# A change to a kernel

A Trainium2 kernel in raw Bass. Each change is traced through the code before it is run; then its result is given, and at the end why.

## The inputs

From the reference program:

~~~python
D_MODEL = 1024
BATCH = 1
SEQ = 256
DEPTH = 1
CHUNK = 64
D_POOL = D_MODEL // 2
POOL_WINDOWS = (2, 4, 8, 16)
POOL_GROUPS = len(POOL_WINDOWS)
POOL_GROUP_DIM = D_POOL // POOL_GROUPS
D_CONV = D_MODEL // 2
CONV_WIDTH = 3
D_IN = D_POOL + 3 * D_CONV + 2 * D_MODEL
N_KEYS = 128
N_EXPERTS = N_KEYS * N_KEYS
PEER_HEADS = 8
PEER_QUERY_DIM = 256
PEER_HALF = PEER_QUERY_DIM // 2
PEER_TOPK = 16
PEER_TOKEN_BLOCK = 128
RMS_EPS = 1e-6
HEAD_DIM = 64
MIX_WIDTH = D_MODEL
RWKV_WIDTH = MIX_WIDTH // 2
MOBA_WIDTH = MIX_WIDTH - RWKV_WIDTH
RWKV_HEADS = RWKV_WIDTH // HEAD_DIM
MOBA_HEADS = MOBA_WIDTH // HEAD_DIM
DECAY_LORA = max(32, int(round(1.8 * D_MODEL ** 0.5 / 32)) * 32)
AAA_LORA = max(32, int(round(1.8 * D_MODEL ** 0.5 / 32)) * 32)
GATE_LORA = max(32, int(round(0.6 * D_MODEL ** 0.8 / 32)) * 32)
RWKV_LN_EPS = 64e-5
RWKV_PROJ = 3 * RWKV_WIDTH + DECAY_LORA + AAA_LORA + GATE_LORA
MOBA_PROJ = 3 * MOBA_WIDTH
IN_COLS = RWKV_PROJ + MOBA_PROJ
TOP_K = 4
def setup_inputs(seed=0):
    out = dict(first_inputs(seed))
    for name, value in second_inputs(seed + 1).items():
        if name != "x":
            out[name + "_2"] = value
    return out
def setup_inputs(seed=0):
    import zlib
    import numpy as np
    out = dict(_drawn_inputs(seed))
    spreads = {}
    factors = {'pool_scale': 2.718,
     'norm1_g_2': 3.817,
     'rwkv_w_up_2': 8.0,
     'rwkv_k_k_2': 36.216,
     'rwkv_k_a_2': 3.604,
     'rwkv_ln_g_2': 38.848,
     'rwkv_ln_b_2': 64.0,
     'q_norm_g_2': 6.982,
     'k_norm_g_2': 7.706,
     'b_router_2': 45.304,
     'b_gate_up_2': 64.0,
     'b_down_2': 190.288,
     'norm2_g_2': 8.0}
    for name, (base, spread) in spreads.items():
        noise = np.random.default_rng([zlib.crc32(name.encode()), seed]).standard_normal(out[name].shape)
        drawn = base * np.exp(spread * noise) if base else spread * noise
        out[name] = __import__('jax').numpy.asarray(drawn.astype(out[name].dtype))
    for name, factor in factors.items():
        out[name] = (out[name] * factor).astype(out[name].dtype)
    return out
~~~

## The kernel

This version passes the check below. Parts that the changes do not touch are left out, as marked.

~~~python
from contextlib import ExitStack
import numpy as np
import concourse.bass as bass
from concourse import mybir
F32 = mybir.dt.float32
U32 = mybir.dt.uint32
I32 = mybir.dt.int32
ALU = mybir.AluOpType
ACT = mybir.ActivationFunctionType
AX_X = mybir.AxisListType.X
P = 128
D = 1024
T = 256
TT = T // P
KD = D // P
CW = 256
CHUNK = KD * CW
SLOTS = 12
D_IN = 4096
POOL_G = 4
HEADS = 8
HP = 2 * HEADS
# ... lines 23 to 29 stand in the diff
W2 = 512
RW = 1824
MB = 1536
NH = 8
HD = 64
CL = 32
NC = T // CL
LN_EPS = 64e-5
NE = 32
TOPE = 4
CAP = 64
PASSES = T // CAP
FF = 1024
LIMIT = 7.0
ALPHA = 1.702
NEG = -1.0e30
LOWEST = -3.0e38
# ... lines 47 to 52 stand in the diff
N_Q = 2048 // CW
N_KEYS = 1
N_ADA = 6 * D // CW
N_MB = MB // CW
N_RW = -(-RW // CW)
# ... lines 58 to 79 left out
COLS = {}
_at = 0
for _name, _n in (("g_mix", 8), ("pool_scale", 4), ("conv_w", 12), ("norm1_g", 8), ("mu", 16), ("w0", 4),
                  ("a0", 4), ("k_k", 4), ("k_a", 4), ("r_k", 4), ("ln_g", 4), ("ln_b", 4), ("q_g", 1),
                  ("k_g", 1), ("norm2_g", 8), ("c", 8)):
    COLS[_name] = (_at, _n)
    _at += _n
# ... lines 87 to 93 stand in the diff
        def sem(name):
            return ctx.enter_context(nc.semaphore(name))
        ring = sb("ring", [P, SLOTS, CHUNK])
        xres = sb("xres", [P, TT, D])
        gates = sb("gates", [P, 2, D])
# ... lines 99 to 102 left out
        ident = sb("ident", [P, P])
        ones = sb("ones", [P, P])
        headblk = sb("headblk", [P, P])
        mask_st = sb("mask_st", [P, 2, P])
        mask_ts = sb("mask_ts", [P, P])
        before = sb("before", [P, P])
# ... lines 109 to 117 left out
        psum = ctx.enter_context(nc.psum_tensor("psum", [P, 8, 512], F32))
        def area(at, *dims, parts=P):
            n = int(np.prod(dims))
            assert at + n <= AR, (at, dims)
            v = arena[0:parts, at:at + n]
# ... lines 123 to 127 left out
        def col(name, i=0):
            at, n = COLS[name]
            assert i < n
            return cols[:, at + i:at + i + 1]
        xn = area(0, TT, D)
        hT = area(2048, KD, T)
# ... lines 134 to 189 left out
        r_, k_, v_ = ps[:, 0:4, :], ps[:, 4:8, :], ps[:, 8:12, :]
# ... lines 191 to 197 left out
        ar = area(15104, 4, 2, T)
        bt = area(17152, 4, T)
        kt_ = area(18176, 4, T)
        bon = area(19200, 4, T)
        restart = area(3072, T)
        nak = area(0, NH, 2, P)
# ... lines 204 to 208 left out
        tok = area(7168, 4, W2)
        rbk = area(11008, NH, 2, P)
# ... lines 211 to 213 left out
        states = [area(9216 + 256 * i, 4, HD) for i in range(3)]
# ... lines 215 to 230 left out
        sct = area(9728, TT, P)
        oh = area(9984, TT, CAP)
        ohw = area(10112, TT, 2 * CAP)
# ... lines 234 to 256 left out
        chunk_done = sem("chunk_done")
        vec_step = sem("vec_step")
# ... lines 259 to 261 left out
        turned = [sem(f"turned{i}") for i in range(4)]
        hT_ready = [sem(f"hT_ready{i}") for i in range(4)]
# ... lines 264 to 320 left out
        tok_mm = sem("tok_mm")
        tok_ready = sem("tok_ready")
        gram_mm = sem("gram_mm")
        gram_out = sem("gram_out")
# ... lines 325 to 335 left out
        q2_out = sem("q2_out")
        yp_mm = sem("yp_mm")
        yp_out = sem("yp_out")
        fg_mm = sem("fg_mm")
        fg_out = sem("fg_out")
        st_mm = sem("st_mm")
        st_out = sem("st_out")
        ys_mm = sem("ys_mm")
        ys_out = sem("ys_out")
# ... lines 345 to 355 left out
        ohw_ready = sem("ohw_ready")
# ... lines 357 to 372 left out
        ye_ready = sem("ye_ready")
        sct_mm = sem("sct_mm")
        sct_ready = sem("sct_ready")
# ... lines 376 to 392 left out
        def _(sp):
# ... lines 394 to 406 left out
            def experts(p):
                with sp.Fori(0, NE) as e:
                    for j in range(E_CHUNKS):
                        n = C_MOE + j
                        sp.wait_ge(chunk_done, e * E_CHUNKS + (p * (NE * E_CHUNKS) + (n - SLOTS + 1)))
                        if j < GU_CHUNKS:
                            src = w_gate_up[e, j * P:(j + 1) * P, :]
                            dst = slot(n)
                        else:
                            q = j - GU_CHUNKS
                            src = w_down[e, q * 2 * P:(q + 1) * 2 * P, :].rearrange("(k p) c -> p k c", p=P)
                            dst = slot(n).rearrange("p (k c) -> p k c", k=2)
                        sp.dma_start(dst, src).then_inc(landed[n % SLOTS], 16)
# ... lines 420 to 426 left out
        def _(pool):
# ... lines 428 to 464 left out
            pool.sem_inc(consts, 1)
            def gather(table, tt, first):
                with pool.Fori(0, HEADS) as i:
                    for q in range(TOPK // GATHER_SLOTS):
                        at = q * GATHER_SLOTS
                        pool.wait_ge(idx_ready, i + (tt * HEADS + 1))
                        pool.sem_inc(free_seen, 1)
                        pool.tensor_copy(st_i[:, at:at + GATHER_SLOTS],
                                         peer_i[:, tt, bass.ds(i * TOPK + at, GATHER_SLOTS)]).then_inc(staged, 1)
                        pool.wait_ge(staged, i * (TOPK // GATHER_SLOTS) + (first // GATHER_SLOTS + q + 1))
                        for k in range(GATHER_SLOTS):
                            if k == 5:
                                pool.wait_ge(s_mm, TT * HP // 4)
                            pool.wait_ge(row_used, i * TOPK + (first + at + k + 1))
                            pool.sem_inc(free_seen, 1)
# ... lines 480 to 485 left out
            at = made[0]
# ... lines 487 to 491 left out
            for sc, m in ((sc0, dist0), (sc1, dist1)):
                for par in range(2):
                    for c in range(4):
                        pool.tensor_scalar(sc[:, 4 * par + c, :], m, 2.0 ** -(2 * c + par + 1), None,
# ... lines 496 to 499 left out
        def _(act):
            act.dma_start(mats[:], matsd).then_inc(loaded_p, 16)
            act.dma_start(brow_r[:], rowsd[:, 2 * D:2 * D + NE].to_broadcast([P, NE])).then_inc(loaded_p, 16)
# ... lines 503 to 507 left out
            def tile_turned(n, dst, tt, banks, scale=None, bias=None):
                for j in range(2):
                    act.wait_ge(turned[n], 2 * tt + j + 1)
                    ts = slice(tt * P, (tt + 1) * P)
                    src = psum[:, banks[j], :].rearrange("p (a t) -> p a t", a=4)
                    if scale is None:
                        act.copy(dst[:, 4 * j:4 * j + 4, ts], src).then_inc(hT_ready[n], 4)
                    else:
                        for i in range(4):
# ... lines 517 to 538 stand in the diff
                if n < 2:
                    act.copy(u_pad[:, 2 * n:2 * n + 2, 16:16 + T], src).then_inc(z_out, 1)
                elif n < 8:
                    act.copy(zT[:, 2 * n - 4:2 * n - 2, :], src).then_inc(z_out, 1)
                else:
                    act.activation(zT[:, 2 * n - 4:2 * n - 2, :], src, ACT.Sigmoid).then_inc(z_out, 1)
            act.wait_ge(group_mm, 1)
            for g in range(POOL_G):
                act.activation(aT[:, g, :], psum[:, 6 + g // 2, (g % 2) * T:(g % 2) * T + T], ACT.Copy,
                               scale=col("pool_scale", g)).then_inc(a_ready, 1)
            act.wait_ge(m_ready, KD)
            act.activation(modcols[:, 0, :], cols[:, COLS["c"][0]:COLS["c"][0] + KD], ACT.Sigmoid).then_inc(cb_sig, 1)
            act.dma_start(gffn, rowsd[:, 0:D].to_broadcast([P, D])).then_inc(loaded_rows, 16)
            act.dma_start(brow[0:97:32, :], badad).then_inc(loaded_rows, 16)
# ... lines 553 to 555 left out
            def scores_kept(n):
                act.wait_ge(s_mm, n + 1)
                act.copy(S[:, n // 4, 4 * (n % 4):4 * (n % 4) + 4, :],
                         psum[:, S_BANK[n % 4], :].rearrange("p (a c) -> p a c", a=4)).then_inc(s_out, 1)
            for n in range(TT * HEADS // PAIR):
# ... lines 561 to 563 left out
                else:
                    act.wait_ge(chunk_done, C_Q + 2 * m + 2)
                act.copy(qT[:, m, :, :], psum[:, 2 + m, :].rearrange("p (a t) -> p a t", a=4)).then_inc(part_out, 1)
# ... lines 567 to 572 left out
            def mod_chunk(n):
                act.wait_ge(chunk_done, C_ADA + n + 1)
                part, at = n // 4, (n % 4) * CW
                src = psum[:, 4 + n % 2, 0:CW]
                if part in (2, 5):
                    act.copy(gates[:, part // 3, at:at + CW], src).then_inc(ada_out, 1)
                else:
                    w = part if part < 2 else part - 1
                    act.copy(mrow[0:1, n % 2, :], src[0:1]).then_inc(ada_out, 1)
                    m = sum(1 for x in range(n) if x // 4 not in (2, 5))
                    act.wait_ge(mcol_mm, m + 1)
                    act.copy(modcols[:, w, 2 * (n % 4):2 * (n % 4) + 2], psum[:, 6, 0:2]).then_inc(mcol_out, 1)
# ... lines 585 to 613 left out
            act.dma_start(gfin, rowsd[:, D:2 * D].to_broadcast([P, D])).then_inc(loaded_rows, 16)
# ... lines 615 to 624 left out
            def late(n):
                act.wait_ge(chunk_done, C_MB + n + 1)
# ... lines 627 to 630 left out
            def turned_weights(i):
                act.wait_ge(pr_mm, i + 1)
                src = psum[:, PR_BANK[i], :]
                if i < 2:
                    act.copy(prT[:, 4 * i:4 * i + 4, 0, :], src.rearrange("p (a t) -> p a t", a=4)).then_inc(prT_ready, 1)
# ... lines 636 to 644 left out
            for b in range(4):
                act.wait_ge(msum_mm, b + 1)
                act.activation(mrs[:, 2 * b:2 * b + 2, :], psum[:, (6, 7, 0, 1)[b], :].rearrange("p (a t) -> p a t", a=2),
                               ACT.Ln, scale=1.0 / HD, bias=stat[:, 6:7]).then_inc(m_norm, 1)
            for i in range(2):
                act.wait_ge(m_norm, 2 * i + 2)
                act.activation(mrs[:, 4 * i:4 * i + 4, :], mrs[:, 4 * i:4 * i + 4, :], ACT.Exp,
                               scale=-0.5).then_inc(m_norm, 1)
# ... lines 653 to 674 left out
            for i, dst, bias in ((0, wd, "w0"), (1, aa, "a0")):
                act.wait_ge(lora_mm, i + 1)
                for c in range(4):
                    src = psum[:, 2 * i + c // 2, (c % 2) * T:(c % 2) * T + T]
                    act.activation(dst[:, c, :], src, ACT.Sigmoid, bias=col(bias, c)).then_inc(sig_out, 1)
# ... lines 680 to 686 left out
            act.activation(t1, t1, ACT.Exp, scale=-0.5).then_inc(knorm_out, 1)
            c = float(np.exp(-0.5))
            act.wait_ge(log_ready, 1)
            act.activation(bt, pc, ACT.Exp, scale=c).then_inc(dec_out, 1)
            act.wait_ge(dec_out, 1)
            act.activation(pc, pc, ACT.Exp, scale=-c).then_inc(dec_out, 1)
            act.activation(wd, wd, ACT.Exp, scale=-c).then_inc(dec_out, 1)
            for tt in range(TT):
                for i in range(0, 4, 2):
                    act.wait_ge(tok_mm, 4 * tt + i + 1)
                    act.copy(tok[:, i, :], psum[:, i, :]).then_inc(tok_ready, 1)
                for lv in range(1, 5):
                    dst = (nts, pw_t)[lv % 2]
                    for q in range(2):
                        act.wait_ge(pt_mm, 8 * tt + 2 * (lv - 1) + q + 1)
                        act.copy(dst[:, 4 * q:4 * q + 4, :],
                                 psum[:, 2 + q, :].rearrange("p (a t) -> p a t", a=4)).then_inc(pt_out, 1)
                act.wait_ge(yp_mm, tt + 1)
                act.copy(yT[:, :, tt * P:(tt + 1) * P],
                         psum[:, 1, :].rearrange("p (a t) -> p a t", a=4)).then_inc(yp_out, 1)
            for b in range(2):
                act.wait_ge(ln_mm, 3 + b)
                act.activation(drs[:, 2 * b:2 * b + 2, :], psum[:, 2 + b, :].rearrange("p (a t) -> p a t", a=2),
                               ACT.Ln, scale=1.0 / HD, bias=stat[:, 7:8]).then_inc(ln_norm, 1)
            act.wait_ge(ln_norm, 2)
            act.activation(drs, drs, ACT.Exp, scale=-0.5).then_inc(ln_norm, 1)
# ... lines 713 to 716 left out
            act.dma_start(bmoe[0:2 * NE], bias_moe.rearrange("r (a c) -> r a c", a=3)).then_inc(loaded_b, 16)
            act.wait_ge(wexp_in, 1)
            act.activation(w4, w4, ACT.Exp).then_inc(wexp_out, 1)
            def front(f):
                act.wait_ge(g_mm, f + 2)
                act.copy(xs, psum[:, 2, :]).then_inc(xs_ready, 1)
            def experts(p):
                front(p * (NE + 1))
                with act.Fori(0, NE) as e:
                    it = p * NE + e
                    f = p * (NE + 1) + e
                    act.wait_ge(gate_ready, it + 1)
                    act.activation(sg, ag, ACT.Sigmoid, scale=ALPHA).then_inc(sg_ready, 1)
# ... lines 730 to 739 stand in the diff
        def _(dve):
            steps = [0]
            def ordered(ins):
                steps[0] += 1
                ins.then_inc(vec_step, 1)
                dve.wait_ge(vec_step, steps[0])
            norms = [0]
            def norm(tt, dst, src):
                norms[0] += 1
                dve.tensor_tensor_reduce(dst, src, src, 1.0 / D, EPS, ALU.mult, ALU.add,
# ... lines 750 to 753 left out
            def scaled(tt, dst, src):
                return dve.tensor_scalar(dst, src, stat[:, 4 + tt:5 + tt], None, ALU.mult)
            dve.sem_inc(row_used, GATHER_SLOTS)
            dve.sem_inc(gu_read, 1)
            dve.sem_inc(acc_done, 1)
# ... lines 759 to 767 left out
            for g in range(POOL_G):
                dve.tensor_scalar(cnt[:, g, :], cnt[:, g, :], float(2 << g), None, ALU.min).then_inc(vec_step, 1)
            steps[0] += POOL_G
            dve.wait_ge(vec_step, steps[0])
# ... lines 772 to 777 left out
            dve.tensor_tensor(pT[:, 0:4:2, :], q_a[:, 0:4:2, 16:], cnt[:, 0:4:2, :], ALU.mult).then_inc(vec_step, 1)
# ... lines 779 to 783 left out
            for t in range(4):
                dve.tensor_scalar(cT[:, t, :], cv[:, t, 0:T], col("conv_w", t), None, ALU.mult).then_inc(vec_step, 1)
            steps[0] += 4
            dve.wait_ge(vec_step, steps[0])
            for w in (1, 2):
                for t in range(4):
                    dve.scalar_tensor_tensor(cT[:, t, :], cv[:, t, w:w + T], col("conv_w", 4 * w + t), cT[:, t, :],
                                             ALU.mult, ALU.add).then_inc(vec_step, 1)
                steps[0] += 4
                dve.wait_ge(vec_step, steps[0])
# ... lines 794 to 796 left out
            for k in range(KD):
# ... lines 798 to 801 left out
                dve.tensor_tensor(ga, ab[:, 0, :], ga, ALU.mult).then_inc(vec_step, 1)
# ... lines 803 to 805 left out
            for tt in range(TT):
                for m in range(N_O1 // 2):
                    if tt == 0:
                        dve.wait_ge(part_mm, m + 1)
                    else:
                        dve.wait_ge(chunk_done, C_O1 + 2 * m + 2)
# ... lines 812 to 820 left out
            at = COLS["c"][0]
# ... lines 822 to 824 left out
            def top16(n, val, ind, of):
                for r in range(2):
                    for i in range(n):
                        dve.max(val(i, r), of(i)).then_inc(vec_step, 1)
                    steps[0] += n
                    dve.wait_ge(vec_step, steps[0])
                    for i in range(n):
                        dve.max_index(ind(i, r), val(i, r), of(i)).then_inc(vec_step, 1)
                    steps[0] += n
                    dve.wait_ge(vec_step, steps[0])
                    if r == 0:
                        for i in range(n):
                            dve.match_replace(of(i), val(i, r), of(i), LOWEST).then_inc(vec_step, 1)
                        steps[0] += n
                        dve.wait_ge(vec_step, steps[0])
# ... lines 840 to 843 left out
            def select_experts(tt, pair):
# ... lines 845 to 850 left out
                at = slice(PAIR * pair * TOPK, PAIR * (pair + 1) * TOPK)
# ... lines 852 to 927 left out
            for i, name in ((0, "norm1_g"), (1, "norm2_g")):
                at, n = COLS[name]
# ... lines 930 to 944 left out
            dve.sem_inc(dots_done, 1)
# ... lines 946 to 959 left out
            for tt, sc in ((0, sc0), (1, sc1)):
                hb = 4 // (tt + 1)
                for b in range(2 * (tt + 1)):
# ... lines 963 to 965 left out
                    dve.scalar_tensor_tensor(s3, src, float(HD) ** -0.5, s3, ALU.mult, ALU.add).then_inc(sc_read, 1)
# ... lines 967 to 982 left out
            def mixed(t):
                n = P if t < 14 else LAST
                at = COLS["mu"][0] + t
                return dve.scalar_tensor_tensor(ps[0:n, t, :], ps[0:n, t, :], cols[0:n, at:at + 1], pt[0:n, t, 1:],
                                                ALU.mult, ALU.add)
            differences(12, 14).then_inc(vec_step, 1)
# ... lines 989 to 997 left out
            for c in range(4):
                dve.tensor_scalar(kk[:, c, :], k_[:, c, :], col("k_k", c), None, ALU.mult).then_inc(vec_step, 1)
            steps[0] += 4
            dve.wait_ge(vec_step, steps[0])
            dve.tensor_tensor(t1, kk, kk, ALU.mult).then_inc(ksq_ready, 1)
            differences(0, 4).then_inc(vec_step, 1)
# ... lines 1004 to 1009 left out
            for c in range(4):
                dve.tensor_tensor_scan(pc[:, c, :], restart, wd[:, c, :], 0.0, ALU.mult, ALU.add).then_inc(vec_step, 1)
            steps[0] += 4
            dve.wait_ge(vec_step, steps[0])
# ... lines 1014 to 1019 left out
            for c in range(4):
                dve.tensor_scalar(t2[:, c, :], aa[:, c, :], -1.0, col("k_a", c), ALU.add, ALU.mult).then_inc(vec_step, 1)
            steps[0] += 4
            dve.wait_ge(vec_step, steps[0])
            ordered(dve.scalar_tensor_tensor(k_, t2, 1.0, k_, ALU.add, ALU.mult))
            for c in range(4):
                dve.scalar_tensor_tensor(t2[:, c, :], r_[:, c, :], col("r_k", c), k_[:, c, :],
# ... lines 1027 to 1031 left out
            ordered(dve.tensor_tensor(kt_, k_, bt, ALU.mult))
            dve.tensor_tensor(bt, bt, aa, ALU.mult).then_inc(vec_step, 1)
            steps[0] += 1
            dve.wait_ge(dec_out, 3)
            dve.tensor_copy(pl, pc[:, :, CL - 1:T:CL]).then_inc(vec_step, 1)
            steps[0] += 1
            dve.scalar_tensor_tensor(ar[:, :, 0, :], kk, -1.0, wd, ALU.mult, ALU.mult).then_inc(vec_step, 1)
            steps[0] += 1
            ordered(dve.tensor_tensor(ar[:, :, 1, :], r_, pc, ALU.mult))
            dve.wait_ge(bon_mm, 1)
            for b in range(2):
                dve.tensor_tensor(bon[:, 2 * b:2 * b + 2, :], psum[:, b, :].rearrange("p (a t) -> p a t", a=2),
                                  v_[:, 2 * b:2 * b + 2, :], ALU.mult).then_inc(tilde, 1)
# ... lines 1045 to 1065 stand in the diff
                                      ALU.mult).then_inc(nt_out, 1)
                dve.wait_ge(vec_step, steps[0])
                dve.tensor_tensor(inv, nak[:, :, 0, :], ident[:].unsqueeze(1).to_broadcast([P, NH, P]),
                                  ALU.add).then_inc(nt_out, 1)
                for lv in range(1, 5):
                    for q in range(2):
                        if lv < 4:
                            dve.wait_ge(ps_mm, 6 * tt + 2 * (lv - 1) + q + 1)
                            dst = pw_s[:, 4 * q:4 * q + 4, :] if lv % 2 else nak[:, 4 * q:4 * q + 4, 0, :]
                            dve.tensor_copy(dst, pair4(q)).then_inc(ps_out, 1)
                    for q in range(2):
                        dve.wait_ge(ix_mm, 8 * tt + 2 * (lv - 1) + q + 1)
                        iv = inv[:, 4 * q:4 * q + 4, :]
                        dve.tensor_tensor(iv, iv, pair4(4 + q), ALU.add).then_inc(ix_out, 1)
                dve.wait_ge(wu_mm, 3 * tt + 1)
                dve.tensor_copy(z2, psum[:, 6, :].rearrange("p (h c) -> p h c", h=NH)).then_inc(wu_out, 1)
                for q in range(2):
                    dve.wait_ge(wu_mm, 3 * tt + q + 2)
                    dve.tensor_copy(nak[:, 4 * q:4 * q + 4, 1, :], pair4((7, 0)[q])).then_inc(wu_out, 1)
                dve.wait_ge(q2_mm, tt + 1)
                dve.tensor_tensor(qt, pair4(0), ar[:, :, 1, tt * P:(tt + 1) * P], ALU.add).then_inc(q2_out, 1)
                ordered(dve.memset(phi, 0.0))
                for c in range(P // CL):
                    dve.wait_ge(fg_mm, 4 * tt + c + 1)
                    f4 = psum[:, 2 + c, 0:T].rearrange("p (a j) -> p a j", a=4)
                    for par in range(2):
                        a, b = HD * par, HD * par + HD
                        dve.tensor_tensor(phi[a:b, c, :, a:b], f4[a:b], ident[a:b, a:b].unsqueeze(1).to_broadcast([HD, 4, HD]),
                                          ALU.add).then_inc(vec_step, 1)
                        steps[0] += 1
                    dve.tensor_copy(gam[:, c, :, :],
                                    psum[:, 2 + c, T:2 * T].rearrange("p (a j) -> p a j", a=4)).then_inc(fg_out, 1)
                for c in range(P // CL):
                    g = tt * (P // CL) + c
                    if g == NC - 1:
                        break
                    nx = states[(g + 1) % 5]
                    dve.wait_ge(st_mm, g + 1)
                    dve.wait_ge(fg_out, 4 * tt + 4)
# ... lines 1105 to 1116 stand in the diff
                s2 = slice(2 * b, 2 * b + 2)
                dve.scalar_tensor_tensor(dn[:, s2, :], psum[:, b, :].rearrange("p (a t) -> p a t", a=2), -1.0 / HD,
                                         yT[:, s2, :], ALU.mult, ALU.add).then_inc(vec_step, 1)
            steps[0] += 2
            dve.wait_ge(vec_step, steps[0])
# ... lines 1122 to 1124 left out
            for c in range(4):
                dve.tensor_scalar(dn[:, c, :], dn[:, c, :], col("ln_g", c), col("ln_b", c), ALU.mult,
                                  ALU.add).then_inc(vec_step, 1)
            steps[0] += 4
            dve.wait_ge(vec_step, steps[0])
            ordered(dve.tensor_tensor(dn, dn, bon, ALU.add))
            dve.tensor_tensor(yT, dn, gg, ALU.mult).then_inc(y_done, 1)
            for tt in range(TT):
                for m in range(N_O2 // 2):
                    if tt == 0:
                        dve.wait_ge(part_mm, 2 + HP // 4 + N_EARLY + m + 1)
                    else:
                        dve.wait_ge(chunk_done, C_O2 + 2 * m + 2)
                    cs = slice(2 * m * CW, 2 * (m + 1) * CW)
# ... lines 1139 to 1144 left out
            ordered(dve.tensor_tensor(lg, psum[:, 5, 0:TT * NE].rearrange("p (a e) -> p a e", a=TT),
                                      brow_r[:].unsqueeze(1).to_broadcast(sh), ALU.add))
# ... lines 1147 to 1159 left out
            dve.sem_inc(picks_ready, 1)
# ... lines 1161 to 1196 left out
            def experts(p):
# ... lines 1198 to 1204 left out
                with dve.Fori(0, NE) as e:
                    it = p * NE + e
                    f = p * (NE + 1) + e
                    front_in(f + 1, e + 1)
                    dve.wait_ge(sct_mm, it + 1)
# ... lines 1210 to 1212 left out
                    ins.then_inc(ohw_ready, 1)
                    dve.wait_ge(gu_mm, it + 1)
# ... lines 1215 to 1217 left out
                    dve.wait_ge(gu_read, it + 2)
                    dve.scalar_tensor_tensor(au, au, 1.0, ag, ALU.add, ALU.mult).then_inc(up_ready, 1)
                    dve.wait_ge(up_ready, it + 1)
                    dve.wait_ge(sg_ready, it + 1)
                    dve.tensor_tensor(ag, au, sg, ALU.mult).then_inc(act_ready, 1)
                    front_out(f + 1)
                    for tt in range(TT):
                        dve.wait_ge(sum_mm, it * TT + (tt + 1))
# ... lines 1226 to 1236 left out
        def _(pe):
# ... lines 1238 to 1328 left out
            for n in range(TT * HEADS // PAIR):
# ... lines 1330 to 1333 left out
                for j in range(2):
                    if tt == 0:
                        chunk(C_Q + 2 * m + j)
                    for c in range(2):
                        at = (2 * j + c) * P
# ... lines 1339 to 1398 left out
            pe.wait_ge(hT_ready[2], KD)
# ... lines 1400 to 1405 left out
            pe.wait_ge(hT_ready[2], 2 * KD)
            pe.wait_ge(part_out, TT * HP // 4 + N_EARLY)
            def late(n):
# ... lines 1409 to 1411 left out
                project(n, 1 if n < N_EARLY else None).then_inc(chunk_done, 1)
            def scores(j):
# ... lines 1414 to 1417 left out
                rows = slice(HD * (b // (tt + 1)), HD * (b // (tt + 1)) + HD)
# ... lines 1419 to 1425 left out
            def turn_weights(j):
# ... lines 1427 to 1433 left out
                for i in range(hb):
                    for kt in range(tt + 1):
                        at = (i * (tt + 1) + kt) * P
# ... lines 1437 to 1480 left out
            for i, rows in ((0, slice(0, 64)), (1, slice(64, 128))):
                for c in range(4):
                    last = pe.matmul(psum[:, 2 * i + c // 2, (c % 2) * T:(c % 2) * T + T],
                                     mats[rows, M_LORA + c * P:M_LORA + (c + 1) * P], ps[rows, 12, :],
# ... lines 1485 to 1497 left out
            pe.wait_ge(rkk_ready, 4)
            pe.wait_ge(sig_out, 4)
            for b in range(2):
                last = pe.matmul(psum[:, b, :], headblk[:], t2[:, 2 * b:2 * b + 2, :].rearrange("p a t -> p (a t)"),
                                 start=True, stop=True)
# ... lines 1503 to 1526 stand in the diff
                    for c in range(4):
                        last = pe.matmul(psum[:, 2 + par, c * P:(c + 1) * P], ar[rows, c, 0, ts], bt[rows, c, ts],
                                         start=True, stop=True)
                last.then_inc(nt_mm, 1)
                pe.wait_ge(nt_out, 3 * tt + 3)
                for lv in range(1, 5):
                    s_src = (lambda h: nak[:, h, 0, :]) if lv % 2 else (lambda h: pw_s[:, h, :])
# ... lines 1534 to 1562 left out
                for h in range(NH):
                    b = (7, 0)[h // 4]
                    at = (h % 4) * P
# ... lines 1566 to 1576 left out
                for par in range(2):
                    for c in range(4):
                        h = 2 * c + par
                        o = psum[HD * par:HD * par + HD, 1, c * P:(c + 1) * P]
                        pe.matmul(o, tok[:, 3, h * HD:(h + 1) * HD], rbk[:, h, 1, :], start=True, stop=False)
                        last = pe.matmul(o, nak[:, h, 1, HD:P], rbk[:, h, 0, :], start=False, stop=True)
                last.then_inc(yp_mm, 1)
                for ch in range(P // CL):
                    rows = slice(CL * ch, CL * ch + CL)
                    for par in range(2):
                        for c in range(4):
                            h = 2 * c + par
                            hs = slice(h * HD, (h + 1) * HD)
                            orow = slice(HD * par, HD * par + HD)
                            pe.matmul(psum[orow, 2 + ch, c * HD:(c + 1) * HD], nak[rows, h, 1, 0:HD], tok[rows, 1, hs],
                                      start=True, stop=True)
                            o = psum[orow, 2 + ch, T + c * HD:T + (c + 1) * HD]
                            pe.matmul(o, tok[rows, 1, hs], nak[rows, h, 1, HD:P], start=True, stop=False)
                            last = pe.matmul(o, tok[rows, 2, hs], tok[rows, 3, hs], start=False, stop=True)
                    last.then_inc(fg_mm, 1)
                for ch in range(P // CL):
                    g = tt * (P // CL) + ch
                    if g == NC - 1:
                        break
                    pe.wait_ge(fg_out, 4 * tt + ch + 1)
                    if g:
                        pe.wait_ge(st_out, g)
                    for c in range(4):
# ... lines 1605 to 1625 stand in the diff
                          start=True, stop=True).then_inc(ln_mm, 1)
            def out_half(tt, n, y, half):
                for k in range(4):
                    last = pe.matmul(psum[:, 4 + 2 * tt + n // 2, (n % 2) * CW:(n % 2 + 1) * CW],
                                     y[:, k, tt * P:(tt + 1) * P], wide(C_O2 + n)[:, 4 * half + k, :],
# ... lines 1631 to 1648 left out
            for n in range(N_O2):
                out_half(1, n, yT, 0).then_inc(chunk_done, 1)
            for tt in range(TT):
                turn_tile(3, xn4[:, tt, :], tt, (0, 1) if tt == 0 else (2, 3))
            pe.wait_ge(hT_ready[3], 2 * KD)
# ... lines 1654 to 1679 left out
            def experts(p):
# ... lines 1681 to 1683 left out
                with pe.Fori(0, NE) as e:
                    it = p * NE + e
                    f = p * (NE + 1) + e
                    def moe_chunk(j):
                        n = C_MOE + j
                        pe.wait_ge(landed[n % SLOTS], it * 16 + uses(n))
                        return slot(n)
                    pe.wait_ge(xT_ready, f + 1)
                    pe.wait_ge(gu_read, it + 1)
                    for kt in range(GU_CHUNKS):
                        w = moe_chunk(kt)
                        x = xT[:, kt % 4, CAP * (kt // 4):CAP * (kt // 4) + CAP]
                        for gu in range(2):
                            for h in range(2):
                                at = gu * FF + h * 512
                                last = pe.matmul(psum[CAP * h:CAP * h + CAP, gu, :], x, w[:, at:at + 512],
                                                 start=(kt == 0), stop=False, skip_group_check=True)
                        last.then_inc(chunk_done, 1)
# ... lines 1702 to 1705 left out
                    pe.wait_ge(ye_ready, it + 1)
# ... lines 1707 to 1709 left out
                    pe.wait_ge(sct_ready, it + 1)
                    front_gather(f + 1)
                    pe.wait_ge(act_ready, it + 1)
                    pe.wait_ge(acc_done, it * TT + 1)
                    for j in range(4):
# ... lines 1715 to 1720 stand in the diff
                        for i in range(2):
                            kt = 2 * q + i
                            a_in = act_t[:, kt % 4, CAP * (kt // 4):CAP * (kt // 4) + CAP]
                            for h in range(2):
                                last = pe.matmul(psum[CAP * h:CAP * h + CAP, 5, :], a_in,
                                                 w[:, i * D + h * 512:i * D + h * 512 + 512],
                                                 start=False, stop=(kt == KD - 1), skip_group_check=True)
# ... lines 1728 to 1739 stand in the diff
                    for tt in range(TT):
                        for h in range(2):
# ... lines 1742 to 1747 stand in the diff
def kernel(**inputs):
    from concourse import bacc
    from concourse.bass_utils import run_bass_kernel_spmd
    a = {n: np.asarray(v) for n, v in inputs.items()}
    f = np.float32
# ... lines 1753 to 1758 left out
    keys = a["sub_keys"][0].reshape(HP, NK, P).transpose(2, 0, 1).reshape(1, P, CHUNK)
    w2 = a["w_in_2"][0]
    whole = RW - LAST
    last = np.concatenate([w2[:, whole:RW].reshape(KD, P, LAST).transpose(1, 0, 2).reshape(P, KD * LAST),
                           np.zeros((P, CHUNK - KD * LAST), f)], axis=1)[None]
    w2 = np.concatenate([w2[:, RW:], w2[:, :whole]], axis=1)
    stream = np.concatenate([
# ... lines 1766 to 1770 left out
    vectors = {
        "g_mix": a["g_mix"], "pool_scale": a["pool_scale"], "conv_w": a["conv_w"], "norm1_g": a["norm1_g_2"],
# ... lines 1773 to 1783 left out
    rows = np.concatenate([a["g_ffn"].reshape(-1), a["g_final"].reshape(-1), a["b_router_2"].reshape(-1)])[None]
    bada = a["b_ada_2"].reshape(4, 6 * CW)
    bg = a["b_gate_up_2"][0].reshape(NE, 2, 2, 512).transpose(0, 2, 1, 3).reshape(2 * NE, D)
    bias_moe = np.concatenate([bg, a["b_down_2"][0].reshape(2 * NE, 512)], axis=1)
# ... lines 1788 to 1799 left out
~~~

## The check

Each version is built for the chip and then run in the instruction-level simulator with its race detector on. The run must end, and the outputs must be finite and agree with the reference within bounds. A version can fail by a data race, a semaphore race, a deadlock, NaN or inf, wrong values, a read of memory that it has not written, or a refusal by the build. The simulator fills memory that was never written with NaN and refuses most reads of bytes that still belong to an earlier tile.

## Change 1, to the kernel above

~~~diff
--- before.py
+++ after.py
@@ -23,7 +23,6 @@
 NK = 128
 TOPK = 16
 HK = HEADS * TOPK
-NEXP_PEER = NK * NK
 EPS = 1e-6
 GATHER_SLOTS = 8
 PAIR = 2
@@ -47,6 +46,7 @@
 S_BANK = (0, 1, 6, 7)
 SC_BANK = (6, 7, 0, 1, 6, 7)
 PR_BANK = (0, 1, 7, 0, 1, 7)
+GRAM_BANK = ((4, 5), (0, 1))
 N_Z = D_IN // CW
 N_BR = 4
 N_O1 = D // CW
@@ -87,7 +87,7 @@
 N_COLS = _at
 M_GROUP, M_LORA, M_GUP, M_ROUTER = 0, 512, 1024, 2048
 N_MATS = M_ROUTER + KD * NE
-def build(nc, xd, stream, colsd, matsd, rowsd, badad, expert_u, expert_v, w_gate_up, w_down, bias_moe, out, dbg=None):
+def build(nc, xd, stream, colsd, matsd, rowsd, badad, expert_u, expert_v, w_gate_up, w_down, bias_moe, out):
     with ExitStack() as ctx:
         def sb(name, shape, dt=F32):
             return ctx.enter_context(nc.sbuf_tensor(name, shape, dt))
@@ -517,22 +517,11 @@
                             k = 4 * j + i
                             act.activation(dst[:, k, ts], src[:, i, :], ACT.Identity, scale=scale(k),
                                            bias=bias(k)).then_inc(hT_ready[n], 1)
-            def turn_out(n, dst, scale=None, bias=None):
-                for k in range(KD):
-                    act.wait_ge(turned[n], k + 1)
-                    src = psum[:, k % 4, 0:T]
-                    if scale is None:
-                        act.copy(dst[:, k, :], src).then_inc(hT_ready[n], 1)
-                    elif bias is None:
-                        act.activation(dst[:, k, :], src, ACT.Copy, scale=scale(k)).then_inc(hT_ready[n], 1)
-                    else:
-                        act.activation(dst[:, k, :], src, ACT.Identity, scale=scale(k),
-                                       bias=bias(k)).then_inc(hT_ready[n], 1)
-            act.sem_inc(ye_ready, 1)
-            act.sem_inc(sct_ready, 1)
             for tt in range(TT):
                 deviation(tt)
-            turn_out(0, hT, lambda k: col("g_mix", k))
+            for k in range(KD):
+                act.wait_ge(turned[0], k + 1)
+                act.activation(hT[:, k, :], psum[:, k % 4, 0:T], ACT.Copy, scale=col("g_mix", k)).then_inc(hT_ready[0], 1)
             for n in range(N_Z):
                 act.wait_ge(chunk_done, C_Z + n + 1)
                 src = psum[:, 2 + n % 4, :].rearrange("p (a t) -> p a t", a=2)
@@ -730,10 +719,10 @@
                     front(f + 1)
                     act.wait_ge(at_mm, it + 1)
                     act.copy(act_t, psum[:, 4, :].rearrange("p (a t) -> p a t", a=4)).then_inc(actT_ready, 1)
+                    act.wait_ge(sct_mm, it + 2)
+                    act.copy(sct, psum[:, 2, 0:2 * P].rearrange("p (a t) -> p a t", a=2)).then_inc(sct_ready, 1)
                     act.wait_ge(y_mm, it + 1)
                     act.copy(ye, psum[:, 5, :]).then_inc(ye_ready, 1)
-                    act.wait_ge(sct_mm, it + 2)
-                    act.copy(sct, psum[:, 2, 0:2 * P].rearrange("p (a t) -> p a t", a=2)).then_inc(sct_ready, 1)
             experts(0)
             further_passes(act, experts)
         @block.vector
@@ -1045,21 +1034,25 @@
             ordered(dve.memset(states[0], 0.0))
             def pair4(bank):
                 return psum[:, bank, :].rearrange("p (a t) -> p a t", a=4)
+            def tokens_kept(tt, i):
+                dve.wait_ge(tok_mm, 4 * tt + i + 1)
+                dve.tensor_copy(tok[:, i, :], psum[:, i, :]).then_inc(tok_ready, 1)
+            def grams_masked(tt, c):
+                for par in range(2):
+                    h = 2 * c + par
+                    dve.wait_ge(gram_mm, 8 * tt + h + 1)
+                    g = psum[:, GRAM_BANK[c % 2][par], :].rearrange("p (a b t) -> p b a t", a=2, b=2)
+                    m = [P, 2, P]
+                    dve.tensor_tensor(nak[:, h, :, :], g[:, 0, :, :], mask_st[:, 0:1, :].to_broadcast(m),
+                                      ALU.mult).then_inc(vec_step, 1)
+                    steps[0] += 1
+                    dve.tensor_tensor(rbk[:, h, :, :], g[:, 1, :, :], mask_st[:, 1:2, :].to_broadcast(m),
+                                      ALU.mult).then_inc(gram_out, 1)
+            tokens_kept(0, 1)
+            tokens_kept(0, 3)
+            for c in range(4):
+                grams_masked(0, c)
             for tt in range(TT):
-                for i in range(1, 4, 2):
-                    dve.wait_ge(tok_mm, 4 * tt + i + 1)
-                    dve.tensor_copy(tok[:, i, :], psum[:, i, :]).then_inc(tok_ready, 1)
-                for c in range(4):
-                    for par in range(2):
-                        h = 2 * c + par
-                        dve.wait_ge(gram_mm, 8 * tt + h + 1)
-                        g = psum[:, 4 + 2 * (c % 2) + par, :].rearrange("p (a b t) -> p b a t", a=2, b=2)
-                        m = [P, 2, P]
-                        dve.tensor_tensor(nak[:, h, :, :], g[:, 0, :, :], mask_st[:, 0:1, :].to_broadcast(m),
-                                          ALU.mult).then_inc(vec_step, 1)
-                        steps[0] += 1
-                        dve.tensor_tensor(rbk[:, h, :, :], g[:, 1, :, :], mask_st[:, 1:2, :].to_broadcast(m),
-                                          ALU.mult).then_inc(gram_out, 1)
                 dve.wait_ge(nt_mm, tt + 1)
                 for par in range(2):
                     dve.tensor_tensor(nts[:, par:NH:2, :], pair4(2 + par), mask_ts[:].unsqueeze(1).to_broadcast([P, 4, P]),
@@ -1105,12 +1098,19 @@
                     ordered(dve.tensor_tensor(nx, psum[:, 6 + g % 2, 0:T].rearrange("p (a i) -> p a i", a=4),
                                               gam[:, c, :, :], ALU.add))
                     dve.tensor_tensor(nx, nx, pl[:, :, g:g + 1].to_broadcast([P, 4, HD]), ALU.mult).then_inc(st_out, 1)
+                    if tt == 0 and c < 2:
+                        tokens_kept(1, (1, 3)[c])
+                    elif tt == 0:
+                        grams_masked(1, c - 2)
                 dve.wait_ge(yp_out, tt + 1)
                 for par in range(2):
                     dve.wait_ge(ys_mm, 2 * tt + par + 1)
                     a, b = HD * par, HD * par + HD
                     yv = yT[a:b, :, tt * P:(tt + 1) * P]
-                    dve.tensor_tensor(yv, yv, pair4(4 + par)[a:b], ALU.add).then_inc(ys_out, 1)
+                    dve.tensor_tensor(yv, yv, pair4(6 + par)[a:b], ALU.add).then_inc(ys_out, 1)
+                if tt == 0:
+                    grams_masked(1, 2)
+                    grams_masked(1, 3)
             dve.wait_ge(ys_out, 4)
             for b in range(2):
                 dve.wait_ge(ln_mm, b + 1)
@@ -1503,24 +1503,30 @@
             last.then_inc(bon_mm, 1)
             pe.wait_ge(tilde, 2)
             pe.wait_ge(sig_out, 10)
+            def turn_tokens(tt, i):
+                src = (ar[:, :, 0, :], bt, kt_, v_)[i]
+                for c in range(4):
+                    last = pe.transpose(psum[:, i, c * P:(c + 1) * P], src[:, c, tt * P:(tt + 1) * P], ident[:])
+                last.then_inc(tok_mm, 1)
+            def grams(tt, c):
+                ts = slice(tt * P, (tt + 1) * P)
+                if c == 1:
+                    pe.wait_ge(tok_ready, 4 * tt + 4)
+                for par in range(2):
+                    h = 2 * c + par
+                    rows = slice(HD * par, HD * par + HD)
+                    if c >= 2:
+                        pe.wait_ge(gram_out, 8 * tt + h - 3)
+                    for i, src in enumerate((bt, kt_)):
+                        last = pe.matmul(psum[:, GRAM_BANK[c % 2][par], i * 2 * P:(i + 1) * 2 * P], src[rows, c, ts],
+                                         ar[rows, c, :, ts], start=True, stop=True)
+                    last.then_inc(gram_mm, 1)
+            for i in range(4):
+                turn_tokens(0, i)
+            for c in range(4):
+                grams(0, c)
             for tt in range(TT):
                 ts = slice(tt * P, (tt + 1) * P)
-                if tt:
-                    pe.wait_ge(ys_out, 2)
-                for i, src in enumerate((ar[:, :, 0, :], bt, kt_, v_)):
-                    for c in range(4):
-                        last = pe.transpose(psum[:, i, c * P:(c + 1) * P], src[:, c, ts], ident[:])
-                    last.then_inc(tok_mm, 1)
-                for c in range(4):
-                    for par in range(2):
-                        h = 2 * c + par
-                        rows = slice(HD * par, HD * par + HD)
-                        if c >= 2:
-                            pe.wait_ge(gram_out, 8 * tt + h - 3)
-                        for i, src in enumerate((bt, kt_)):
-                            last = pe.matmul(psum[:, 4 + 2 * (c % 2) + par, i * 2 * P:(i + 1) * 2 * P], src[rows, c, ts],
-                                             ar[rows, c, :, ts], start=True, stop=True)
-                        last.then_inc(gram_mm, 1)
                 pe.wait_ge(tok_ready, 4 * tt + 4)
                 for par in range(2):
                     rows = slice(HD * par, HD * par + HD)
@@ -1605,21 +1611,34 @@
                         last = pe.matmul(psum[:, 6 + g % 2, c * HD:(c + 1) * HD], phi[:, ch, c, :], states[g % 5][:, c, :],
                                          start=True, stop=True)
                     last.then_inc(st_mm, 1)
+                    if tt == 0:
+                        if ch == 0:
+                            pe.wait_ge(q2_out, 1)
+                            pe.wait_ge(yp_out, 1)
+                            pe.wait_ge(fg_out, 4)
+                        if ch < 2:
+                            turn_tokens(1, 2 * ch)
+                            turn_tokens(1, 2 * ch + 1)
+                        else:
+                            grams(1, ch - 2)
                 pe.wait_ge(q2_out, tt + 1)
                 pe.wait_ge(fg_out, 4 * tt + 4)
                 if tt:
                     pe.wait_ge(st_out, NC - 1)
                 else:
-                    pe.wait_ge(st_out, P // CL - 1)
+                    pe.wait_ge(st_out, P // CL)
                 for par in range(2):
                     rows = slice(HD * par, HD * par + HD)
                     for c in range(4):
                         for ch in range(P // CL):
                             g = tt * (P // CL) + ch
                             at = c * P + ch * CL
-                            last = pe.matmul(psum[rows, 4 + par, at:at + CL], states[g % 5][rows, c, :],
+                            last = pe.matmul(psum[rows, 6 + par, at:at + CL], states[g % 5][rows, c, :],
                                              qt[rows, c, ch * CL:(ch + 1) * CL], start=True, stop=True)
                     last.then_inc(ys_mm, 1)
+                if tt == 0:
+                    grams(1, 2)
+                    grams(1, 3)
             pe.wait_ge(ys_out, 4)
             for b in range(2):
                 pe.matmul(psum[:, b, :], headblk[:], yT[:, 2 * b:2 * b + 2, :].rearrange("p a t -> p (a t)"),
@@ -1715,6 +1734,10 @@
                         last = pe.transpose(psum[:, 4, j * P:(j + 1) * P], ag[:, j * P:(j + 1) * P], ident[:])
                     last.then_inc(at_mm, 1)
                     front_turn(f + 1)
+                    pe.wait_ge(ohw_ready, it + 1)
+                    for tt in range(TT):
+                        last = pe.transpose(psum[:, 2, tt * P:(tt + 1) * P], ohw[:, tt, :], ident[:])
+                    last.then_inc(sct_mm, 1)
                     pe.wait_ge(actT_ready, it + 1)
                     for q in range(DN_CHUNKS):
                         w = moe_chunk(GU_CHUNKS + q)
@@ -1728,12 +1751,6 @@
                         if q < DN_CHUNKS - 1:
                             last.then_inc(chunk_done, 1)
                     last.then_inc(y_mm, 1)
-                    pe.wait_ge(ohw_ready, it + 1)
-                    for tt in range(TT):
-                        last = pe.transpose(psum[:, 2, tt * P:(tt + 1) * P], ohw[:, tt, :], ident[:])
-                        if tt == 0:
-                            last.then_inc(chunk_done, 1)
-                    last.then_inc(sct_mm, 1)
                     pe.wait_ge(sct_ready, it + 2)
                     pe.wait_ge(ye_ready, it + 2)
                     pe.wait_ge(xT_ready, f + 2)
@@ -1742,6 +1759,8 @@
                             rows = slice(CAP * h, CAP * h + CAP)
                             last = pe.matmul(psum[:, (6, 3)[tt] + h, :], sct[rows, tt, :], ye[rows, :],
                                              start=True, stop=True)
+                            if tt == 0 and h == 0:
+                                last.then_inc(chunk_done, 1)
                         last.then_inc(sum_mm, 1)
             experts(0)
             further_passes(pe, experts)
~~~

### Trace

1. The diff in order.
- `NEXP_PEER` is removed, `GRAM_BANK = ((4, 5), (0, 1))` is added, and the `dbg` argument is dropped.
- ACT prologue: `turn_out` is inlined for hT. `act.sem_inc(ye_ready, 1)` and `act.sem_inc(sct_ready, 1)` are removed.
- ACT experts: the `sct` copy (PSUM bank 2) moves ahead of the `ye` copy (bank 5).
- DVE: token copies and gram masks become helpers. The tt=1 work is placed inside tt=0's state loop and after its ys adds. The ys adds read banks 6/7 instead of 4/5.
- PE recurrence: `turn_tokens` and `grams` become helpers, and tt=1 is issued early. The `ys_out` 2 wait goes, `st_out` 3 becomes 4, and ys writes banks 6/7.
- PE experts: the `ohw` transposes move ahead of the down matmuls. One `chunk_done` moves to the first scatter matmul.

2. Small hunks. `NEXP_PEER` has no printed use; other uses cannot be seen. The inlined hT loop keeps `turned[0]` at k+1, bank `k % 4` and one `hT_ready[0]` increment per k, which is what `turn_out(0, hT, scale)` did with `bias` None. It closes there.

3. tt=0 grams. Tokens fill banks 0..3, and grams c=0 fills banks 4,5. Does c=1 in banks 0,1 overwrite unread tokens? `if c == 1: pe.wait_ge(tok_ready, 4 * tt + 4)` requires all four copies, two from ACT and two from DVE. For c=2, h=4 and 5 wait for `gram_out` 1 and 2, the reads of banks 4,5. For c=3, h=6 and 7 wait for 3 and 4, the reads of banks 0,1. On DVE the `nak` op precedes the `rbk` op that increments, and the Trainium skill (TensorE page) calls DVE strict FIFO. Closed.

4. After grams(0,3), banks 0,1 are reused by the level matmuls. PE first waits `nt_out` 3. DVE issues that increment (the `inv` op) after all eight masks, and FIFO order puts their reads earlier. Closed by `pe.wait_ge(nt_out, 3 * tt + 3)`.

5. Early tt=1 tokens. At ch=0 PE waits for `q2_out` 1 (bank 0 read), `yp_out` 1 (bank 1 read) and `fg_out` 4 (banks 2..5 read), then turns tokens 0 and 1, giving `tok_mm` 6. At ch=1 it turns 2 and 3, giving `tok_mm` 8. DVE at c=0 waits for 4+1+1=6, and at c=1 for 8. ACT waits for 5 and 7 after its `yp_out` copy. Is `tok` still being read? The yp and fg matmuls were issued before these transposes. The TensorE page states that matmuls complete in program order, so `tok_mm` implies those reads are over. Closed.

6. Can the interleaving form a cycle? PE ch=1 waits for `st_out` 1, which DVE c=0 gives before `tokens_kept(1, 1)`. PE ch=2 waits for 2, then issues grams(1,0) into banks 4,5, already free by `fg_out` 4. PE ch=3 waits for 3, issues st g=3, then grams(1,1), which waits for `tok_ready` 8. That is reached by ACT's two copies and DVE's c=0 and c=1 work, none of which needs anything later from PE. DVE c=2 masks h=0,1 at `gram_mm` 9,10, and c=3 masks h=2,3 at 11,12. Each is issued by PE at the same trip. There is no cycle.

7. `nak` and `rbk` are rewritten by these masks. Their tt=0 readers on PE precede the gram matmuls, so `gram_mm` covers them.

8. ys in banks 6/7. State g=2 uses bank 6 and g=3 uses bank 7. The new wait `st_out` 4 follows DVE's read of g=3. `states[0..3]` are held; g=3 writes `states[4]`. In tt=1, g=4 writes `states[0]`, after DVE waited for `ys_mm` 2. In tt=1, `st_out` 7 covers g=6 in bank 6 and g=5 in bank 7. The removed `ys_out` 2 wait guarded banks 4,5 before grams. Now ys sits in 6/7, whose next writers come after PE's wait for `nt_out` 6, issued on DVE after both ys adds. Closed.

9. grams(1,2) waits for `gram_out` 9 and 10, and grams(1,3) for 11 and 12. DVE supplies 9..12 at c=2 and c=3, before the ys adds. Then it masks c=2 and c=3 as its last tt=0 work. The final ln matmuls in banks 0,1 wait for `ys_out` 4. This part holds on every printed line.

10. Expert reordering. PE issues at_mm, the front turn, `ohw` transposes into bank 2, then down matmuls into bank 5. ACT copies xs from bank 2 in `front(f + 1)`, then bank 4, then waits for `sct_mm` it+2, then for `y_mm` it+1. Both producers run in that same order. The body of `front_turn` is left out. `chunk_done` still gets one increment for the last down chunk, now after its matmuls by TensorE order, so the total per expert is unchanged.

11. The two removed increments. Which count does each wait need? PE in one expert has `pe.wait_ge(ye_ready, it + 1)`, then `pe.wait_ge(sct_ready, it + 1)`, and later `pe.wait_ge(sct_ready, it + 2)` and `pe.wait_ge(ye_ready, it + 2)`. ACT adds one to each per expert. With a starting value of 1, it=0 sees 1, then 2 after the copies. At it=31 it needs 32, then 33. These agree only with a starting value of exactly 1.

12. Could a left-out line supply another starting increment? Then the version before the change would start at 2. Its it=0 wait `ye_ready` 2 would be met before ACT copied `ye`, and the scatter matmul would read `ye` with nothing ordering it. `xT_ready` f+2 concerns another buffer. The passing version therefore started at 1, all of it from the removed lines. The diff adds no replacement increment on any engine.

13. Follow it=0 after the change. `ye_ready` is 0. PE reaches `pe.wait_ge(ye_ready, 1)`, placed after the gate/up matmuls and before the activation transposes. The only increment is ACT's `act.copy(ye, psum[:, 5, :])`, behind `act.wait_ge(y_mm, 1)`. `y_mm` is incremented by the last down matmul, which PE issues after the blocked wait. PE waits for ACT and ACT for PE. `sct_ready` has the same loop: PE wants 1 before it issues `at_mm` 1, while ACT's sct copy comes after waiting for `at_mm` 1. DVE then stops for want of later PE work.

14. Weighing. The recurrence rewrite, riskiest at banks 0,1 and 6,7, closes through `tok_ready` 4tt+4 and `st_out` 4, so no race is expected ahead of the expert loop. The missing starting increments are certain on every schedule and stop the first expert. The forecast is a deadlock at `pe.wait_ge(ye_ready, it + 1)` with it=0.

Verdict before the run: it deadlocks (chance of passing: 3 in 100).

### Result

The version deadlocked.

~~~text
DeadlockException: Deadlock detected!
simulate(): machine quiescent with 12 timeline(s) still parked — deadlock:
  Core 0: ACT waits for DVE, DVE waits for PE, PE waits for ACT.
  The program has branches, so an instruction said to be still to come may never run.
  Core 0: ACT is stuck at I-1590 (Activation, kernel.py:718): gate_ready (Sem242) is 0 and must be >= 1. DVE I-4236 (TensorScalarPtr, kernel.py:1215) would add 1, but DVE is stuck at it; 1 more instruction would add to it.
  Core 0: DVE is stuck at I-4236 (TensorScalarPtr, kernel.py:1215): gu_mm (Sem238) is 0 and must be >= 1. PE I-7006 (Matmult, kernel.py:1726) would add 1, but PE is stuck at it; 1 more instruction would add to it.
  Core 0: PE is stuck at I-7006 (Matmult, kernel.py:1726): ye_ready (Sem249) is 0 and must be >= 1. ACT I-1602 (TensorCopy, kernel.py:725) would add 1, but comes 6 instructions after I-1590, where ACT is stuck; 1 more instruction would add to it.
  Core 0: PL is stuck at I-7242 (EventSemaphore, just after kernel.py:498): barrier_Pool_Activation_PE_DVE_SP_gather (Sem96) is 0 and must be >= 4. SP I-7239 (Drain, just af
~~~

## Trying a fix

Steps 11 to 13 found that `ye_ready` is 0 where PE needs 1; in the message this is PE's I-7006, ACT's I-1602 would add 1 but follows I-1590, and `gate_ready` and `gu_mm` at 0 close the ring. Both removed starting increments must return, since `sct_ready` has the same slip.

~~~diff
--- before.py
+++ after.py
@@ -518,4 +518,6 @@
                             act.activation(dst[:, k, ts], src[:, i, :], ACT.Identity, scale=scale(k),
                                            bias=bias(k)).then_inc(hT_ready[n], 1)
+            act.sem_inc(ye_ready, 1)
+            act.sem_inc(sct_ready, 1)
             for tt in range(TT):
                 deviation(tt)
~~~

Both semaphores start at 1 again, so expert 0 passes the waits for 1 and needs the copies for 2; expert 31 needs 32, then 33. `sct_mm` orders the moved `sct` copy after the previous scatter, and `chunk_done` keeps its total. The left-out `front_turn` and the previously unreached expert order could still hide a race on bank 2, but `sct_ready` and `xs_ready` likely guard it. A pass is expected. Chance of passing: 90 in 100.

The patched version passed the check.

The run confirms that the two starting increments let every expert finish with correct outputs; the patched version was not run on a chip. The patch cures the fault: it restores initial counts, adds no ordering beyond what the counts had before, and keeps both reorderings. ACT could also raise them just before `experts(0)`. Neither increment was tested alone. The forecast's remark on `front_turn` and `xs_ready` guessed at left-out lines.

## Why change 1 failed

The rule is the code's own count: a wait for `it + 1` placed ahead of the loop's producer needs one unit before the first expert. The two `act.sem_inc` lines protected this before the change. They are sound credits, because at expert 0 no earlier expert's `ye` or `sct` copy has to finish, and the `it + 2` waits still require the real copies. A chip would hang too (not run): the Trainium skill's page on debugging hangs names unsatisfiable semaphore waits as a cause.

The trace in hindsight. The forecast was right, and for the real cause. Steps 11 and 13 decided it. Step 13 said only that DVE stops for want of later PE work; the message adds that it waits for `gu_mm`, which the blocked matmul itself would raise. ACT is stopped at `gate_ready`, ahead of the waits for `at_mm` and `y_mm` that step 13 named, so the reported ring runs through DVE. Step 12 is false where it says that, with `ye_ready` starting at 2, nothing would order the scatter's read of `ye`. Before the change ACT copied `ye` ahead of `sct`, so PE's wait for `sct_ready` at `it + 2` would still have ordered it, and the passing run alone did not exclude a second starting increment on `ye_ready`. The value 0 in the message confirms that no left-out line seeds `ye_ready`, so the conclusion of step 12 holds. The patched version keeps the rewritten recurrence and the reordered expert work, so the check found no fault in either; that settles the doubts only for the simulator. Step 10 left the body of `front_turn` open.

To carry over. When a cleanup inlines or deletes a helper, treat bare `sem_inc` lines beside it as separate code: evaluate each consumer's wait at iteration 0 and find the increment that satisfies it before the loop's own producer can run.
